# A change to a kernel

A Trainium2 kernel in raw Bass for eight cores. Each change is traced through the code before it is run; then its result is given, and at the end why.

## The inputs

From the reference program:

~~~python
D_MODEL = 1024
BATCH = 4
SEQ = 4096
DEPTH = 1
DEC_BATCH = 16
DEC_SEQ = 32
CHUNK = 64
GLA_HEADS = 4
GLA_DK = 128
GLA_DV = 256
GLA_KEY = GLA_HEADS * GLA_DK
GLA_VAL = GLA_HEADS * GLA_DV
GLA_RANK = 16
GLA_TAU = 16.0
CONV_DIM = D_MODEL
CONV_W = 3
D_FF = -(-8 * D_MODEL // (3 * 256)) * 256
N_MOD = 6
EPS = 1e-6
IN_SIZES = (GLA_KEY, GLA_KEY, GLA_VAL, GLA_VAL, GLA_RANK, CONV_DIM, CONV_DIM, CONV_DIM, D_MODEL, D_MODEL)
IN_DIM = sum(IN_SIZES)
def setup_inputs(seed: int = 0) -> dict:
    key = jax.random.key(seed)
    ks = jax.random.split(key, 24)
    f32 = jnp.float32
    D = D_MODEL
    def nrm(k, shape, scale):
        return jax.random.normal(k, shape, f32) * scale
    return {
        'x_prompt': nrm(ks[0], (BATCH, SEQ, D), 1.0),
        'x_sample': nrm(ks[1], (DEC_BATCH, DEC_SEQ, D), 1.0),
        'c_prompt': nrm(ks[2], (BATCH, D), 1.0),
        'c_sample': nrm(ks[3], (DEC_BATCH, D), 1.0),
        'state_gla': nrm(ks[4], (DEPTH, DEC_BATCH, GLA_HEADS, GLA_DK, GLA_DV), 0.5),
        'cache_conv': nrm(ks[5], (DEPTH, DEC_BATCH, CONV_W - 1, CONV_DIM), 1.0),
        'w_mod': nrm(ks[6], (DEPTH, D, N_MOD * D), 0.5 * D ** -0.5),
        'b_mod': nrm(ks[7], (DEPTH, N_MOD * D), 0.02),
        'norm1_g': 1.0 + nrm(ks[8], (DEPTH, D), 0.02),
        'w_in': nrm(ks[9], (DEPTH, D, IN_DIM), D ** -0.5),
        'w_alpha': nrm(ks[10], (DEPTH, GLA_RANK, GLA_KEY), GLA_RANK ** -0.5),
        'b_alpha': nrm(ks[11], (DEPTH, GLA_KEY), 0.02),
        'gla_norm_g': 1.0 + nrm(ks[12], (DEPTH, GLA_DV), 0.02),
        'w_gla_out': nrm(ks[13], (DEPTH, GLA_VAL, D), GLA_VAL ** -0.5),
        'conv_w': nrm(ks[14], (DEPTH, CONV_W, CONV_DIM), CONV_W ** -0.5),
        'conv_b': nrm(ks[15], (DEPTH, CONV_DIM), 0.02),
        'w_conv_out': nrm(ks[16], (DEPTH, CONV_DIM, D), CONV_DIM ** -0.5),
        'w_o': nrm(ks[17], (DEPTH, D, D), D ** -0.5),
        'norm2_g': 1.0 + nrm(ks[18], (DEPTH, D), 0.02),
        'w_ffn_in': nrm(ks[19], (DEPTH, D, 2 * D_FF), D ** -0.5),
        'w_ffn_out': nrm(ks[20], (DEPTH, D_FF, D), D_FF ** -0.5),
        'norm_f_g': 1.0 + nrm(ks[21], (D,), 0.02),
    }
~~~

## The kernel

This version passes the check below. Parts that the changes do not touch are left out, as marked.

~~~python
import itertools
import numpy as np
from contextlib import ExitStack
import concourse.bass as bass
import concourse.mybir as mybir
from concourse.bass_utils import run_bass_kernel_spmd
F32 = mybir.dt.float32
BF16 = mybir.dt.bfloat16
AF = mybir.ActivationFunctionType
ALU = mybir.AluOpType
AX = mybir.AxisListType
D = 1024
KT = 8
IN_DIM = 8208
DFF = 2816
NH = 4
EPS = 1e-6
O_Q, O_K, O_V, O_G, O_A, O_CB, O_CC, O_CH, O_GA, O_GB = 0, 512, 1024, 2048, 3072, 3088, 4112, 5136, 6160, 7184
# ... lines 19 to 21 left out
TP = 2048
TM = 2112
TX = 2114
GRP = [(0, 512), (512, 384), (896, 384), (1280, 384), (1664, 448)]
NG = 5
GTILES = [[0, 1, 2, 3], [4, 5, 6], [7, 8, 9], [10, 11, 12], [13, 14, 15, 16]]
TGRP = [g for g in range(NG) for _ in GTILES[g]]
NPB = 4
# ... lines 30 to 36 left out
class Reg:
    __slots__ = ("name", "lw", "rd", "ov")
    def __init__(self, name):
        self.name = name
        self.lw = None
        self.rd = []
        self.ov = []
# ... lines 44 to 46 left out
class Op:
    __slots__ = ("eng", "fn", "deps", "signal", "count", "dma", "dsem", "dval", "idx", "tag", "pos")
    def __init__(self, eng, fn, dma):
        self.eng = eng
# ... lines 51 to 57 left out
class Prog:
# ... lines 59 to 65 left out
    def op(self, eng, fn, reads=(), writes=(), dma=False, pe_acc=False):
# ... lines 67 to 117 left out
    def emit(self, nc, es, final_wait_eng="sp"):
        sems = {e: es.enter_context(nc.semaphore("s_" + e)) for e in self.ENGS}
        dsems = {e: [es.enter_context(nc.semaphore("d_%s%d" % (e, i))) for i in range(self.NDMA[e])]
# ... lines 121 to 133 left out
        def make(e):
            def body(eng):
                waited = {}
                for o in prog.ops[e]:
                    need = {}
                    for d in o.deps:
                        if d.dma:
                            s, v = d.dsem, d.dval
                        else:
                            s, v = sems[d.eng], d.count
# ... lines 144 to 148 left out
                    for k, (s, v) in need.items():
                        eng.wait_ge(s, v)
# ... lines 151 to 156 left out
                if e == final_wait_eng:
                    for e2 in prog.ENGS:
                        n = prog.ndma[e2]
                        for i in range(min(n, prog.NDMA[e2])):
                            cnt = (n - 1 - i) // prog.NDMA[e2] + 1
                            eng.wait_ge(dsems[e2][i], 16 * cnt)
# ... lines 163 to 165 left out
def build():
    nc = bass.Bass("TRN2", target_bir_lowering=False)
    P = Prog()
# ... lines 169 to 173 left out
    xp = din("xp", (NPB * 512, D))
# ... lines 175 to 200 left out
    with es:
        def sb(name, shape, dt=F32):
            return es.enter_context(nc.sbuf_tensor("sb_" + name, list(shape), dt))
        NW = 13
        wring = sb("wring", (128, NW, 1024), BF16)
        wregs = [Reg("w%d" % i) for i in range(NW)]
        held = set()
        wctr = [0]
        A0 = 0
        C0 = KT * TX * 2
        B0 = 17 * 4096
        D0 = B0 + KT * TM * 2
# ... lines 213 to 216 left out
        def view(off, nbytes, dt=BF16):
            v = arena[:, off // 2:(off + nbytes) // 2]
            return v if dt == BF16 else v.bitcast(F32)
        def mreg(name, ranges, grp_):
            r = Reg(name)
            regions.append((r, ranges, grp_))
            return r
        def fm_regs(name, off, nk, width, cols, grp_):
            return [[mreg("%s_%d_%d" % (name, k, i), [(off + (k * width + c0) * 2, off + (k * width + c0 + n) * 2)], grp_)
                     for i, (c0, n) in enumerate(cols)] for k in range(nk)]
        CH = [(i * 128, 128) for i in range(16)] + [(TP, 64)]
        hT = view(A0, KT * TX * 2).rearrange("p (k t) -> p k t", k=KT)
        r_hT = fm_regs("hT", A0, KT, TX, GRP, "hT")
        r_hTh = mreg("hTh", [(A0 + (k * TX + TM) * 2, A0 + (k * TX + TX) * 2) for k in range(KT)], "hT")
        xres = view(A0, 17 * 4096, F32).rearrange("p (n d) -> p n d", d=D)
        r_xres = [[mreg("xres%d_%d" % (i, hf), [(A0 + i * 4096 + hf * 2048, A0 + i * 4096 + hf * 2048 + 2048)], "xres") for hf in range(2)]
                  for i in range(17)]
        ucbT = view(C0, KT * TM * 2).rearrange("p (k t) -> p k t", k=KT)
        r_ucb = fm_regs("ucb", C0, KT, TM, GRP, "ucb")
        qdT = view(B0, NH * TM * 2).rearrange("p (h t) -> p h t", h=NH)
        r_qd = fm_regs("qd", B0, NH, TM, CH, "qk")
        kdT = view(B0 + NH * TM * 2, NH * TM * 2).rearrange("p (h t) -> p h t", h=NH)
        r_kd = fm_regs("kd", B0 + NH * TM * 2, NH, TM, CH, "qk")
        ogT = view(B0, KT * TM * 2).rearrange("p (k t) -> p k t", k=KT)
        r_og = [mreg("og%d" % i, [(B0 + (k * TM + c0) * 2, B0 + (k * TM + c0 + n) * 2) for k in range(KT)], "og") for i, (c0, n) in enumerate(CH)]
        h2T = view(B0, KT * TM * 2).rearrange("p (k t) -> p k t", k=KT)
        r_h2 = fm_regs("h2", B0, KT, TM, GRP, "h2")
        nfg = view(B0, 4096, F32)
        r_nfg = mreg("nfg", [(B0, B0 + 4096)], "nfg")
        mT = view(D0, KT * TM * 2).rearrange("p (k t) -> p k t", k=KT)
        r_mT = fm_regs("mT", D0, KT, TM, GRP, "mT")
        actT = view(D0, 11 * TM * 2).rearrange("p (k t) -> p k t", k=11)
        r_act = fm_regs("act", D0, 11, TM, GRP, "act")
        def ring(name, off, nbytes, n, grp_, dt=BF16):
            vs, rs = [], []
            for i in range(n):
                vs.append(view(off + i * nbytes, nbytes, dt))
# ... lines 254 to 264 stand in the diff
        r_S32 = [mreg("S32_%d" % h, [(D0 + 34816 + h * 1024, D0 + 34816 + (h + 1) * 1024)], "gla") for h in range(NH)]
        Sbf = view(D0 + 38912, 2048).rearrange("p (h v) -> p h v", h=NH)
        r_Sbf = [mreg("Sbf_%d" % h, [(D0 + 38912 + h * 512, D0 + 38912 + (h + 1) * 512)], "gla") for h in range(NH)]
        kdP, r_kdP = [], []
        for i in range(2):
            o_ = C0 + 22528 + i * 4096
            kdP.append(view(o_, 4096).rearrange("p (h t) -> p h t", h=NH))
# ... lines 272 to 280 stand in the diff
        Gbf, r_Gbf = ring("Gbf", C0 + 22528, 2048, NH, "fin")
        bcM, r_bcM = ring("bcM", D0, TM * 4, 2, "gate", F32)
        aT = view(D0 + 40960, TM * 2)
        r_aT = [mreg("aT%d" % i, [(D0 + 40960 + c0 * 2, D0 + 40960 + (c0 + n) * 2)], "gate") for i, (c0, n) in enumerate([(i * 512, 512) for i in range(4)] + [(TP, 64)])]
        gsg, r_gsg = ring("gsg", D0, 2048, 17, "gsg")
        gB1 = view(D0 + 34816, 8192, F32).rearrange("p (a d) -> p a d", a=2)
        r_gB1 = [mreg("gB1_%d" % i, [(D0 + 34816 + i * 4096, D0 + 34816 + (i + 1) * 4096)], "gB1") for i in range(2)]
        Sbfs = view(C0 + 17408, 4096).rearrange("p (s h v) -> p s h v", s=2, h=NH)
        r_Sbfs = [mreg("Sbfs%d" % s, [(C0 + 17408 + s * 2048, C0 + 17408 + (s + 1) * 2048)], "gla") for s in range(2)]
        s0s, r_s0s = ring("s0s", C0 + 21504, 4096, 2, "gla", F32)
        sTm, r_sTm = ring("sTm", D0 + 40960, 1024, 2, "gla")
        kdtm, r_kdtm = ring("kdtm", D0 + 43008, 1024, 2, "gla")
        ogb, r_ogb = ring("ogb", U0, 2048, 2, "gla")
        vtm, r_vtm = ring("vtm", U0 + 4096, 2048, 2, "gla")
        ojunk = view(U0 + 14336, 2048)
        r_ojunk = [mreg("ojunk%d" % h, [(U0 + 14336 + h * 512, U0 + 14336 + (h + 1) * 512)], "gla") for h in range(NH)]
        grow = view(U0, 8192, F32).rearrange("p (a d) -> p a d", a=2)
        r_grow = [mreg("grow%d" % i, [(U0 + i * 4096, U0 + (i + 1) * 4096)], "grow") for i in range(2)]
        ubr, r_ubr = ring("ubr", U0 + 8192, 2056, 2, "conv", F32)
        NU4 = 2 + GRP[4][1] - 64 + 34 * 2
        ub4 = view(U0 + 12304, NU4 * 4, F32)
        r_ub4 = mreg("ub4", [(U0 + 12304, U0 + 12304 + NU4 * 4)], "conv")
        xin, r_xin = ring("xin", U0, 4096, 4, "xin", F32)
        xin2, r_xin2 = ring("xinB", D0 + 21504, 4096, 4, "xin", F32)
        xin, r_xin = xin + xin2, r_xin + r_xin2
        for s_ in (9, 11, 0):
            xin.append(wring[:, s_:s_ + 2, :].rearrange("p a b -> p (a b)").bitcast(F32))
            r_xin.append(Reg("xinW%d" % s_))
            overlap(r_xin[-1], wregs[s_])
            overlap(r_xin[-1], wregs[s_ + 1])
        xnb_, r_xnb = ring("xnb", U0, 2048, 2, "late")
        tmpA, r_tmpA = ring("tmpA", U0 + 4096, 2048, 2, "late", F32)
        gB2 = view(U0 + 8192, 8192, F32).rearrange("p (a d) -> p a d", a=2)
        r_gB2 = [mreg("gB2_%d" % i, [(U0 + 8192 + i * 4096, U0 + 8192 + (i + 1) * 4096)], "late") for i in range(2)]
        for ia in range(len(regions)):
            ra, rga, ga_ = regions[ia]
            for ib in range(ia + 1, len(regions)):
                rb, rgb, gb_ = regions[ib]
                if ga_ != gb_ and any(l1 < h2 and l2 < h1 for (l1, h1) in rga for (l2, h2) in rgb):
                    overlap(ra, rb)
        wa = sb("wa", (128, KT, 16), BF16); r_wa = Reg("wa")
        walpha = sb("walpha", (16, 512), BF16); r_walpha = Reg("walpha")
        vecs = sb("vecs", (128, NV)); r_vecs = Reg("vecs")
        gn = sb("gn", (128, 256)); r_gn = Reg("gn")
        identf = sb("identf", (128, 128)); r_identf = Reg("identf")
        identb = sb("identb", (128, 128), BF16); r_identb = Reg("identb")
        maskT = sb("maskT", (128, 128)); r_maskT = Reg("maskT")
        maskS = sb("maskS", (64, 64)); r_maskS = Reg("maskS")
        rmask = sb("rmask", (128, 576)); r_rmask = Reg("rmask")
        flag = sb("flag", (128, 1)); r_flag = Reg("flag")
        cTf = sb("cTf", (128, KT, 3)); r_cTf = Reg("cTf")
        cTb = sb("cTb", (128, KT, 3), BF16); r_cTb = Reg("cTb")
        modT = sb("modT", (128, 4, KT, 3)); r_modT = [Reg("modT%d" % i) for i in range(4)]
        consts = sb("consts", (128, 4)); r_consts = Reg("consts")
        onesb = sb("onesb", (128, 1), BF16); r_onesb = Reg("onesb")
# ... lines 336 to 342 stand in the diff
        rstdo = sb("rstdo", (128, 2, 4)); r_rstdo = [Reg("rstdo%d" % i) for i in range(2)]
        prevS = sb("prevS", (128, KT, 4)); r_prevS = Reg("prevS")
        ulastS = sb("ulastS", (128, KT, 4)); r_ulastS = Reg("ulastS")
        ulastP = sb("ulastP", (128, KT, 2)); r_ulastP = Reg("ulastP")
        aTp = sb("aTp", (16, 2, 512), BF16); r_aTp = [Reg("aTp%d" % i) for i in range(2)]
        NT4 = 4
        tmpB = sb("tmpB", (128, NT4, 512)); r_tmpB = [Reg("tmpB%d" % i) for i in range(NT4)]
        psum = es.enter_context(nc.psum_tensor("psum", [128, 8, 512], F32))
        r_ps = [Reg("ps%d" % i) for i in range(8)]
        ps_ctr = [0]
        def newbank():
            i = ps_ctr[0] % 8
            ps_ctr[0] += 1
            return i
        def newpair():
            if ps_ctr[0] % 2:
                ps_ctr[0] += 1
            i = ps_ctr[0] % 8
            ps_ctr[0] += 2
            return i
        def psf(b):
            return psum[:, b, :]
        def psf2(b):
            return psum[:, b:b + 2, :].rearrange("p a b -> p (a b)")
        def psb(b):
            return psum[:, b, :].bitcast(BF16)
        sel = sb("sel", (3, 2, 128)); r_sel = Reg("sel")
        ctr = {}
        def rot(name, n):
            i = ctr.get(name, 0) % n
            ctr[name] = ctr.get(name, 0) + 1
            return i
        def dma(eng, out, in_, reads, writes):
            return P.op(eng, lambda e: e.dma_start(out=out, in_=in_), reads=reads, writes=writes, dma=True)
        def act(out, in_, func, reads, writes, bias=None, scale=None, accum_out=None):
            kw = {}
            if bias is not None:
                kw["bias"] = bias
            if scale is not None:
                kw["scale"] = scale
            if accum_out is not None:
                kw["accum_out"] = accum_out
            return P.op("act", lambda e: e.activation(out=out, in_=in_, func=func, **kw), reads=reads, writes=writes)
        def tt(out, in0, in1, op, reads, writes, eng="dve"):
            return P.op(eng, lambda e: e.tensor_tensor(out=out, in0=in0, in1=in1, op=op), reads=reads, writes=writes)
        def ts(out, in0, s1, s2, op0, op1, reads, writes, eng="dve"):
            if s2 is None:
                return P.op(eng, lambda e: e.tensor_scalar(out=out, in0=in0, scalar1=s1, scalar2=None, op0=op0), reads=reads, writes=writes)
            return P.op(eng, lambda e: e.tensor_scalar(out=out, in0=in0, scalar1=s1, scalar2=s2, op0=op0, op1=op1), reads=reads, writes=writes)
        def stt(out, in0, scalar, in1, op0, op1, reads, writes, eng="dve"):
            return P.op(eng, lambda e: e.scalar_tensor_tensor(out=out, in0=in0, scalar=scalar, in1=in1, op0=op0, op1=op1), reads=reads, writes=writes)
        def cp(out, in_, reads, writes, eng="dve"):
            return P.op(eng, lambda e: e.tensor_copy(out=out, in_=in_), reads=reads, writes=writes)
        def mm(out, lhsT, rhs, start, stop, reads, writes):
            return P.op("pe", lambda e: e.matmul(out, lhsT=lhsT, rhs=rhs, start=start, stop=stop), reads=reads, writes=writes)
        def tr(out, in_, ident, reads, writes):
            return P.op("pe", lambda e: e.transpose(out=out, in_=in_, identity=ident), reads=reads, writes=writes)
        class W:
# ... lines 401 to 403 left out
            def lhs(self, k):
                return wring[:, self.s, k * 128:(k + 1) * 128]
# ... lines 406 to 413 left out
        def wfm(part, i, after=()):
            s = wslot()
            dma("pool", wring[:, s, :], wfm_d[FM_OFF[part] + i], reads=after, writes=[wregs[s]])
            return W(s)
# ... lines 418 to 421 left out
        def run(g):
            for _ in g:
                pass
# ... lines 425 to 440 left out
        def spread(gens):
            todo = [[g, n, 0] for g, n in gens]
            while todo:
                e = min(todo, key=lambda x: (x[2] + 0.5) / x[1])
                try:
                    next(e[0])
                    e[2] += 1
                except StopIteration:
                    todo.remove(e)
# ... lines 450 to 471 left out
        mdregs = []
        def mod_fm_gen(parts, bank=newbank):
            for (pi, six, mi) in parts:
                for kk in range(8):
                    u = wfm("md", pi * 8 + kk)
                    b = bank()
                    for k in range(KT):
                        mm(psf(b)[:, 0:3], u.lhs(k), cTb[:, k, :], k == 0, k == KT - 1, [u.reg, r_cTb], [r_ps[b]])
                    col = V_BMOD + six * 8 + kk
                    ts(modT[:, mi, kk, :], psf(b)[:, 0:3], vecs[:, col:col + 1], None, ALU.add, None, [r_ps[b], r_vecs], [r_modT[mi]])
                    mdregs.append(u.reg)
                    yield
                if mi in (1, 3):
                    voff = V_N1 if mi == 1 else V_N2
                    for s_ in range(3):
                        stt(modT[:, mi, :, s_], modT[:, mi, :, s_], 1.0, vecs[:, voff:voff + 8], ALU.add, ALU.mult,
                            [r_modT[mi], r_vecs], [r_modT[mi]])
        def mod_tm_gen():
            cp(sel[0:3, 0, :], identf[0:3, 0:1].broadcast_to([3, 128]), [r_identf], [r_sel])
            cp(sel[0:3, 1, 0:32], identf[0:3, 1:2].broadcast_to([3, 32]), [r_identf], [r_sel])
            cp(sel[0:3, 1, 32:64], identf[0:3, 2:3].broadcast_to([3, 32]), [r_identf], [r_sel])
            for six, gB, r_gB, bo in ((2, gB1, r_gB1, 0), (5, gB2, r_gB2, D)):
                dma("sp", grow[0:3, 1, :], bcp_d[0:3, bo:bo + D], [], [r_grow[1]])
                for k in range(KT):
                    u = wrow(w_mod[k * 128:(k + 1) * 128, six * D:(six + 1) * D])
                    for hf in range(2):
                        mm(psf(6 + hf)[0:3, :], cTb[:, k, :], u.row(hf * 512, 512), k == 0, k == KT - 1, [r_cTb, u.reg], [r_ps[6 + hf]])
                    yield
                for hf in range(2):
                    tt(grow[0:3, 0, hf * 512:(hf + 1) * 512], psf(6 + hf)[0:3, :], grow[0:3, 1, hf * 512:(hf + 1) * 512], ALU.add, [r_ps[6 + hf], r_grow[1]], [r_grow[0]])
                yield
                for ty in range(2):
                    R = 128 if ty == 0 else 64
                    for hf in range(2):
                        b = 6 + hf
                        mm(psf(b)[0:R, :], sel[0:3, ty, 0:R], grow[0:3, 0, hf * 512:(hf + 1) * 512], True, True, [r_sel, r_grow[0]], [r_ps[b]])
                        act(gB[0:R, ty, hf * 512:(hf + 1) * 512], psf(b)[0:R, :], AF.Copy, [r_ps[b]], [r_gB[ty]])
                    yield
        xlast = [0]
        def norm_a(i, after=[]):
            tiles = blk_tiles(i)
            gi = rot("ssq", 4)
            n = len(tiles)
            c0, c1 = gi * 4, gi * 4 + n
            srcs = []
            for j, (src, R) in enumerate(tiles):
                xi = 8 + j if i == NPB + NG - 2 else rot("xin", 8)
                xlast[0] = xi
                xo = rot("xnP", 16) if i < NPB else 16 + rot("xnM", 11)
                dma("sp", xin[xi][0:R, :], src, after, [r_xin[xi]])
                srcs.append((xi, xo, R))
            xts[i] = [(xo, R) for (_, xo, R) in srcs]
            yield
            for j, (xi, xo, R) in enumerate(srcs):
                act(xnP[xo][0:R, :], xin[xi][0:R, :], AF.Square, [r_xin[xi]], [r_xnP[xo], r_ssq[gi]], accum_out=ssq[0:R, gi * 4 + j:gi * 4 + j + 1])
                yield
            act(rstd[:, c0:c1], ssq[:, c0:c1], AF.Ln, [r_ssq[gi], r_consts], [r_rstd[gi]], scale=1.0 / D, bias=consts[:, 0:1])
# ... lines 529 to 535 stand in the diff
            tiles = xts[i]
            np_ = sum(R for _, R in tiles if R == 128)
            ns = sum(R for _, R in tiles if R < 128)
            for kp in range(4):
                b = newbank()
                for kk in range(2):
                    k = kp * 2 + kk
                    c = 0
                    for (xo, R) in tiles:
# ... lines 545 to 550 stand in the diff
                    if ns:
                        runs += [(np_, 32, 1), (np_ + 32, 32, 2)]
                    for (c, n, seq) in runs:
# ... lines 554 to 605 stand in the diff
            for t in range(4):
                ki = pb * 4 + t
# ... lines 608 to 614 stand in the diff
            xs_ = [xts[j // 4][j % 4][0] for j in range(NT)]
            for h in range(NH):
                b = newpair()
                for hf in range(2):
                    for j in range(NT):
                        mm(psf(b + hf), kdtmP[j][:, h * 128:(h + 1) * 128], xnP[xs_[j]][:, hf * 512:(hf + 1) * 512], j == 0, j == NT - 1,
                           [r_kdtmP[j], r_xnP[xs_[j]]], [r_ps[b + hf]])
                        if j % 8 == 7:
                            yield
                    (act(Gbf[h][:, hf * 512:(hf + 1) * 512], psf(b + hf), AF.Copy, [r_ps[b + hf]], [r_Gbf[h]]) if hf else
                     cp(Gbf[h][:, hf * 512:(hf + 1) * 512], psf(b + hf), [r_ps[b + hf]], [r_Gbf[h]]))
            b = newbank()
            for h in range(NH):
                for j in range(NT):
                    mm(psf(b)[:, h:h + 1], kdtmP[j][:, h * 128:(h + 1) * 128], onesb[:, :], j == 0, j == NT - 1, [r_kdtmP[j], r_onesb], [r_ps[b]])
            cp(ksum[:], psf(b)[:, 0:4], [r_ps[b]], [r_ksum])
            yield
        def pre_final_a():
            for h in range(NH):
                b = newbank()
                for k in range(KT):
                    tr(psb(b)[:, k * 128:(k + 1) * 128], Gbf[h][:, k * 128:(k + 1) * 128], identb[:, :], [r_Gbf[h], r_identb], [r_ps[b]])
                tt(GT[:, :, h * 128:(h + 1) * 128], psb(b).rearrange("p (k d) -> p k d", k=KT), modT[:, 1, :, 0:1].broadcast_to([128, KT, 128]), ALU.mult,
                   [r_ps[b], r_modT[1]], [r_GT])
                yield
            b = newbank()
            ti = rot("tmpB", NT4)
            cp(tmpB[:, ti, :].rearrange("p (h d) -> p h d", h=NH), ksum[:].unsqueeze(2).broadcast_to([128, NH, 128]), [r_ksum], [r_tmpB[ti]])
            for h in range(NH):
                mm(psf(b)[:, h * 128:(h + 1) * 128], tmpB[:, ti, h * 128:(h + 1) * 128], identf[:, :], True, True, [r_tmpB[ti], r_identf], [r_ps[b]])
            for k in range(KT):
                stt(GT[:, k, :], psf(b), modT[:, 0, k, 0:1], GT[:, k, :], ALU.mult, ALU.add, [r_ps[b], r_modT[0], r_GT], [r_GT])
            yield
        def pre_final_b(wv):
            bs = [newbank() for _ in range(NH)]
            for k in range(KT):
                for h in range(NH):
                    mm(psf(bs[h])[:, 0:256], GT[:, k, h * 128:(h + 1) * 128], wv[k].row(h * 256, 256), k == 0, k == KT - 1, [r_GT, wv[k].reg], [r_ps[bs[h]]])
# ... lines 653 to 665 left out
        def gate_h(h):
            bi = h % 2
            for i, (c0, n) in enumerate(GG):
                ti = rot("tmpB", NT4)
# ... lines 670 to 674 left out
                P.op("dve", lambda e, c0=c0, n=n, m0=m0, ti=ti: e.tensor_tensor_scan(out=bcM[bi][:, c0:c0 + n], data0=rmask[:, m0:m0 + n], data1=tmpB[:, ti, 0:n],
                                                                                     initial=0.0, op0=ALU.mult, op1=ALU.add),
                     reads=[r_rmask, r_tmpB[ti]], writes=[r_bcM[bi]])
# ... lines 678 to 680 left out
        def qk_h(h, wq, wk):
            bi = h % 2
            for w_, OUT, r_OUT, is_q in ((wq, qdT, r_qd, True), (wk, kdT, r_kd, False)):
                for gi_, (c0, n) in enumerate(GRP):
# ... lines 685 to 687 left out
                    ti = rot("tmpB", NT4)
# ... lines 689 to 696 left out
        def g_gen(wg):
            for t in range(17):
                c0, R = tile_cols(t)
                g_ = TGRP[t]
                for hf in range(2):
# ... lines 702 to 704 left out
                    ti = rot("tmpB", NT4)
# ... lines 706 to 903 left out
        def cache_out(src, nrow, regs_src, dst, bank):
            for half in range(2):
# ... lines 906 to 909 left out
                ti = rot("tmpB", NT4)
# ... lines 911 to 913 left out
        def y_gen(bank):
            for c in range(KT):
                ws = [wfm("ga", c), wfm("go", c), wfm("gb", c), wfm("co", c)]
                for g, (c0, n) in enumerate(GRP):
                    prev = None
                    for i in range(2):
# ... lines 920 to 923 left out
                        ti = rot("tmpB", NT4)
# ... lines 925 to 941 left out
        def wo_gen(wo, filler):
            xv = [xnb_[0], xnb_[1]] + [tmpB[:, i, :].bitcast(BF16) for i in range(2)]
            xg = [r_xnb[0], r_xnb[1], r_tmpB[0], r_tmpB[1]]
            st = {}
# ... lines 946 to 957 left out
            def stats(t):
                R = tile_cols(t)[1]
                gi = rot("ssq", 4)
                sc = gi * 4
                xi = rot("xnb4", 4)
# ... lines 963 to 966 left out
            def scale(t):
                R = tile_cols(t)[1]
                xi, gi = st[t]
                ts(xv[xi][0:R, :], xres[0:R, t, :], rstd[0:R, gi * 4:gi * 4 + 1], None, ALU.mult, None, r_xres[t] + [r_rstd[gi]], [xg[xi]])
            def post(t):
                c0, R = tile_cols(t)
                g_ = TGRP[t]
                xi, gi = st[t]
                for (k0, nk, on_act) in ((0, 4, True), (4, 2, True), (6, 2, False)):
# ... lines 976 to 979 left out
                    for kk in range(nk):
                        k = k0 + kk
                        for (co, nn, seq) in ([(0, 128, 0)] if R == 128 else [(0, 32, 1), (32, 32, 2)]):
                            o_ = h2T[:, k, c0 + co:c0 + co + nn]
                            i_ = psb(b)[:, kk * 128 + co:kk * 128 + co + nn]
# ... lines 985 to 1001 left out
        def ffn1_gen(part):
            for j in range(11):
                jj = part * 11 + j
                w1, w2 = wfm("f1", jj), wfm("f1", 22 + jj)
                for g, (c0, n) in enumerate(GRP):
# ... lines 1007 to 1009 left out
                    ti = rot("tmpB", NT4)
# ... lines 1011 to 1014 left out
                    tt(actT[:, j, c0:c0 + n], psf(bu)[:, 0:n], tmpB[:, ti, 0:n], ALU.mult, [r_ps[bu], r_tmpB[ti]], [r_act[j][g]])
                    yield
        def ffn2_gen(part):
# ... lines 1018 to 1023 left out
            st = {}
            def final(t):
                R = tile_cols(t)[1]
                gi = st[t]
                stt(xres[0:R, t, :], xres[0:R, t, :], rstd[0:R, gi * 4:gi * 4 + 1], nfg[0:R, :], ALU.mult, ALU.mult, r_xres[t] + [r_rstd[gi], r_nfg], r_xres[t])
                dma("sp", y_dst(t), xres[0:R, t, :], r_xres[t], [])
            for t in range(17):
                c0, R = tile_cols(t)
                g_ = TGRP[t]
                ty = 0 if t < NPT else 1
                for hf in range(2):
                    b = newbank()
                    for j in range(11):
                        mm(psf(b)[0:R, :], actT[:, j, c0:c0 + R], us[j].row(hf * 512, 512), j == 0, j == 10, [r_act[j][g_], us[j].reg], [r_ps[b]])
                    ta = rot("tmpA", 2)
                    xr = xres[0:R, t, hf * 512:(hf + 1) * 512]
                    tt(tmpA[ta][0:R, 0:512], psf(b)[0:R, :], gB2[0:R, ty, hf * 512:(hf + 1) * 512], ALU.mult, [r_ps[b], r_gB2[ty]], [r_tmpA[ta]])
                    tt(xr, tmpA[ta][0:R, 0:512], xr, ALU.add, [r_tmpA[ta], r_xres[t][hf]], [r_xres[t][hf]])
                    if part == 1 and hf == 0 and t > 0:
                        final(t - 1)
                if part == 1:
                    gi = rot("ssq", 4)
                    sc = gi * 4
                    st[t] = gi
                    xi = rot("xnb", 2)
                    act(xnb_[xi][0:R, :], xres[0:R, t, :], AF.Square, r_xres[t], [r_xnb[xi], r_ssq[gi]], accum_out=ssq[0:R, sc:sc + 1])
                    act(rstd[0:R, sc:sc + 1], ssq[0:R, sc:sc + 1], AF.Ln, [r_ssq[gi], r_consts], [r_rstd[gi]], scale=1.0 / D, bias=consts[0:R, 0:1])
                    act(rstd[0:R, sc:sc + 1], rstd[0:R, sc:sc + 1], AF.Exp, [r_rstd[gi]], [r_rstd[gi]], scale=-0.5)
# ... lines 1052 to 1097 stand in the diff
        dma("sp", xin[ti][0:4, :], cc0_d[:, :], [], [r_xin[ti]])
        for c in range(KT):
            tr(psf(b)[:, c * 4:(c + 1) * 4], xin[ti][0:4, c * 128:(c + 1) * 128], identf[0:4, 0:4], [r_xin[ti], r_identf], [r_ps[b]])
        cp(prevS[:], psf(b)[:, 0:KT * 4].rearrange("p (c f) -> p c f", f=4), [r_ps[b]], [r_prevS])
        spread([(gate_a(), 5), (itertools.islice(state, 3), 3)])
        spread([(gate_h(0), 5), (state, 4)])
        wq = [wfm("q", h, [r_hT[0][1]]) for h in range(2)]
        for h in range(NH):
            if h + 1 < NH:
                interleave(qk_h(h, wq[h], wk[h]), gate_h(h + 1))
            else:
                interleave(qk_h(h, wq[h], wk[h]), pre_final_a())
            if h + 2 < NH:
                wq.append(wfm("q", h + 2))
        held.clear()
        for s in range(2):
            dma("sp", s0s[s].rearrange("p (h v) -> p h v", h=NH), s0_d[s].rearrange("h p v -> p h v"), [], [r_s0s[s]])
        for s in range(2):
            cp(Sbfs[:, s, :, :], s0s[s].rearrange("p (h v) -> p h v", h=NH), [r_s0s[s]], [r_Sbfs[s]])
            for h in range(NH):
                act(s0s[s][:, h * 256:(h + 1) * 256], s0s[s][:, h * 256:(h + 1) * 256], AF.Copy, [r_s0s[s], r_eb[h]], [r_s0s[s]], scale=eb[:, h, 16 + s:17 + s])
        wg = [wrow(w_in[k * 128:(k + 1) * 128, O_G:O_G + D]) for k in range(KT)]
        run(g_gen(wg))
        conv = conv_gen(mbank)
        next(conv)
        wv = []
        for k in range(KT):
            u = wrow(w_in[k * 128:(k + 1) * 128, O_V:O_V + D])
            held.add(u.s)
            wv.append(u)
        next(conv)
        next(conv)
        next(conv)
        next(conv)
        run(pre_final_b(wv))
        gla = gla_gen(wv)
        spread([(gla, 114), (conv, 75)])
# ... lines 1135 to 1157 left out
def prepare_inputs(ncores, x_prompt, x_sample, c_prompt, c_sample, state_gla, cache_conv, w_mod, b_mod, norm1_g,
# ... lines 1159 to 1161 left out
    half_tok = TP
# ... lines 1163 to 1170 left out
    bcp[:, 0:D] = np.broadcast_to(np.asarray(b_mod[0, 2 * D:3 * D], f), (128, D))
    bcp[:, D:2 * D] = np.broadcast_to(np.asarray(b_mod[0, 5 * D:6 * D], f), (128, D))
    bcp[:, 2 * D:3 * D] = np.broadcast_to(np.asarray(norm_f_g, f), (128, D))
    gnb = np.ascontiguousarray(np.broadcast_to(np.asarray(gla_norm_g[0], f), (128, 256)))
# ... lines 1175 to 1185 left out
    parts = []
    for nm, _ in FM_PARTS:
        if nm in cols:
            o, n = cols[nm]
            parts.append(_fm_tiles(wi[:, o:o + n]))
        elif nm == "go":
            parts.append(_fm_tiles(np.asarray(w_gla_out[0], f)))
        elif nm == "co":
            parts.append(_fm_tiles(np.asarray(w_conv_out[0], f)))
        elif nm == "f1":
            parts.append(_fm_tiles(np.asarray(w_ffn_in[0], f)))
        else:
            parts.append(_fm_tiles(np.concatenate([wm[:, 0:2 * D], wm[:, 3 * D:5 * D]], axis=1)))
    wfm = np.ascontiguousarray(np.concatenate(parts, axis=0))
    wa = np.ascontiguousarray(wi[:, O_A:O_A + 16].reshape(KT, 128, 16).transpose(1, 0, 2).reshape(128, KT * 16))
    shared = dict(wfm=wfm, wa=wa, w_mod=wm, w_in=wi, w_alpha=np.asarray(w_alpha[0], f), w_o=np.asarray(w_o[0], f),
                  w_ffn_out=np.asarray(w_ffn_out[0], f), vecs=vecs, gn=gnb, bcp=bcp, ident=ident, maskT=maskT, maskS=maskS, rmask=rmask)
    in_maps = []
    for c in range(ncores):
        sq, hf = c // 2, c % 2
# ... lines 1206 to 1212 stand in the diff
        m["flag"] = np.full((128, 1), float(hf), f)
        m["s0"] = np.ascontiguousarray(np.asarray(state_gla[0, 2 * c:2 * c + 2], f))
        m["cc0"] = np.ascontiguousarray(np.asarray(cache_conv[0, 2 * c:2 * c + 2], f).reshape(4, D))
        in_maps.append(m)
    return in_maps
def assemble(ncores, res):
    f = np.float32
    nseq = ncores // 2
    half_tok = TP
    y_prompt = np.zeros((nseq, 2 * half_tok, D), f)
    y_sample = np.zeros((2 * ncores, 32, D), f)
    sgp = np.zeros((1, nseq, NH, 128, 256), f)
    ccp = np.zeros((1, nseq, 2, D), f)
    sgs = np.zeros((1, 2 * ncores, NH, 128, 256), f)
    ccs = np.zeros((1, 2 * ncores, 2, D), f)
    for c in range(ncores):
        r = res[c]
        sq, hf = c // 2, c % 2
        y_prompt[sq, hf * half_tok:(hf + 1) * half_tok] = r["ym"]
        y_sample[2 * c:2 * c + 2] = np.asarray(r["ys"]).reshape(2, 32, D)
        if hf == 1:
            sgp[0, sq] = r["sp"]
            ccp[0, sq] = r["cp"]
# ... lines 1236 to 1247 left out
~~~

## The check

Each version is built for the chip and then run in the instruction-level simulator with its race detector on. The run must end, and the outputs must be finite and agree with the reference within bounds. A version can fail by a data race, a semaphore race, a deadlock, NaN or inf, wrong values, a read of memory that it has not written, or a refusal by the build. The simulator fills memory that was never written with NaN and refuses most reads of bytes that still belong to an earlier tile.

## Change 1, to the kernel above

~~~diff
--- before.py
+++ after.py
@@ -254,11 +254,11 @@
                 rs.append(mreg("%s%d" % (name, i), [(off + i * nbytes, off + (i + 1) * nbytes)], grp_))
             return vs, rs
         xnP, r_xnP = ring("xnP", B0, 2048, 16, "pre")
-        for o_, n_ in ((C0, 3), (C0 + 30720, 2), (D0 + 16384, 2), (D0 + 37888, 4)):
+        for o_, n_ in ((C0, 3), (C0 + 30720, 2), (D0 + 16448, 2), (D0 + 37888, 4)):
             xa, xb = ring("xnQ%d" % o_, o_, 2048, n_, "pre")
             xnP, r_xnP = xnP + xa, r_xnP + xb
         hTp, r_hTp = [], []
-        for c_ in (1536, 512, 1024):
+        for c_ in (0, 512, 1024, 1536):
             hTp.append(hT[:, :, c_:c_ + 512])
             r_hTp.append([mreg("hTp%d_%d" % (c_, k), [(A0 + (k * TX + c_) * 2, A0 + (k * TX + c_ + 512) * 2)], "pre") for k in range(KT)])
         S32 = view(D0 + 34816, 4096, F32).rearrange("p (h v) -> p h v", h=NH)
@@ -272,9 +272,18 @@
             r_kdP.append([mreg("kdP%d_%d" % (i, h), [(o_ + h * 1024, o_ + (h + 1) * 1024)], "pre") for h in range(NH)])
         bcP, r_bcP = [], []
         for i in range(2):
-            o_ = D0 + i * 8192
-            bcP.append(view(o_, 8192, F32).rearrange("p (h t) -> p h t", h=NH))
-            r_bcP.append([mreg("bcP%d_%d" % (i, h), [(o_ + h * 2048, o_ + (h + 1) * 2048)], "pre") for h in range(NH)])
+            o_ = D0 + i * 8208
+            bcP.append(view(o_, 8208, F32).rearrange("p (h t) -> p h t", h=NH))
+            r_bcP.append([mreg("bcP%d_%d" % (i, h), [(o_ + h * 2052, o_ + (h + 1) * 2052)], "pre") for h in range(NH)])
+        o_ = C0 + 34816
+        wam = view(o_, 256).rearrange("p (k c) -> p k c", k=KT)
+        r_wam = mreg("wam", [(o_, o_ + 256)], "pre")
+        shb = view(o_ + 256, 16)
+        r_shb = mreg("shb", [(o_ + 256, o_ + 272)], "pre")
+        bk = view(o_ + 288, 16, F32)
+        r_bk = mreg("bk", [(o_ + 288, o_ + 304)], "pre")
+        ba = view(o_ + 320, 4, F32)
+        r_ba = mreg("ba", [(o_ + 320, o_ + 324)], "pre")
         kdtmP, r_kdtmP = ring("kdtmP", C0 + 6144, 1024, 16, "pre")
         GT = view(C0 + 6144, 8192).rearrange("p (k d) -> p k d", k=KT)
         r_GT = mreg("GT", [(C0 + 6144, C0 + 6144 + 8192)], "fin")
@@ -336,7 +345,7 @@
         nbal = sb("nbal", (128, 4)); r_nbal = Reg("nbal")
         ssq = sb("ssq", (128, 16)); r_ssq = [Reg("ssq%d" % i) for i in range(4)]
         rstd = sb("rstd", (128, 16)); r_rstd = [Reg("rstd%d" % i) for i in range(4)]
-        nbP = sb("nbP", (128, 2, 4)); r_nbP = [Reg("nbP%d" % i) for i in range(2)]
+        car = sb("car", (128, NH)); r_car = Reg("car")
         ksum = sb("ksum", (128, 4)); r_ksum = Reg("ksum")
         eb = sb("eb", (128, NH, 18)); r_eb = [Reg("eb%d" % h) for h in range(NH)]
         ssqo = sb("ssqo", (128, 2, 4)); r_ssqo = [Reg("ssqo%d" % i) for i in range(2)]
@@ -529,7 +538,7 @@
             act(rstd[:, c0:c1], rstd[:, c0:c1], AF.Exp, [r_rstd[gi]], [r_rstd[gi]], scale=-0.5)
             yield
             for j, (xi, xo, R) in enumerate(srcs):
-                ts(xnP[xo][0:R, :], xin[xi][0:R, :], rstd[0:R, c0 + j:c0 + j + 1], None, ALU.mult, None, [r_xin[xi], r_rstd[gi]], [r_xnP[xo]])
+                ts(xnP[xo][0:R, :], xin[xi][0:R, :], rstd[0:R, c0 + j:c0 + j + 1], None, ALU.mult, None, [r_xin[xi], r_rstd[gi]], [r_xnP[xo]], eng='dve' if i < 3 else 'pool')
                 if j % 2 == 1:
                     yield
         def norm_b(i, dst, dregs, col0):
@@ -545,6 +554,15 @@
                         tr(psb(b)[:, kk * 512 + c:kk * 512 + c + R], xnP[xo][0:R, k * 128:(k + 1) * 128], identb[0:R, 0:R],
                            [r_xnP[xo], r_identb], [r_ps[b]])
                         c += R
+                if i < NPB:
+                    o_, i_ = dst[:, kp * 2:kp * 2 + 2, 0:512], psb(b).rearrange("p (k c) -> p k c", k=2)
+                    dr = [dregs[kp * 2], dregs[kp * 2 + 1]]
+                    if i < 2 and kp % 2:
+                        act(o_, i_, AF.Copy, [r_ps[b]], dr)
+                    else:
+                        cp(o_, i_, [r_ps[b]], dr)
+                    yield
+                    continue
                 for kk in range(2):
                     k = kp * 2 + kk
                     runs = [(0, np_, 0)]
@@ -554,52 +572,74 @@
                         o_ = dst[:, k, col0 + c:col0 + c + n]
                         i_ = psb(b)[:, kk * 512 + c:kk * 512 + c + n]
                         rr = [r_ps[b], r_modT[1], r_modT[0]]
-                        if kp == 0 or (kp == 2 and i % 2):
+                        if kp == 0 and i < NPB + 1:
                             act(o_, i_, AF.Identity, rr, [dregs[k]], scale=modT[:, 1, k, seq:seq + 1], bias=modT[:, 0, k, seq:seq + 1])
                         else:
                             ts(o_, i_, modT[:, 1, k, seq:seq + 1], modT[:, 0, k, seq:seq + 1], ALU.mult, ALU.add, rr, [dregs[k]])
                 yield
         def norm_t(i):
             if i < NPB:
-                return norm_b(i, hTp[i % 3], r_hTp[i % 3], 0)
+                return norm_b(i, hTp[i % 4], r_hTp[i % 4], 0)
             g = i - NPB
             return norm_b(i, hT, [r_hT[k][g] for k in range(KT)], GRP[g][0])
         def blk_tiles(i):
             if i < NPB:
-                return [(xp[((NPB - 1 - i) * 4 + j) * 128:((NPB - 1 - i) * 4 + j + 1) * 128, :], 128) for j in range(4)]
+                return [(xp[(i * 4 + j) * 128:(i * 4 + j + 1) * 128, :], 128) for j in range(4)]
             return [(xm[t * 128:(t + 1) * 128, :], 128) if t < NPT else (xs[:, :], 64) for t in GTILES[i - NPB]]
         xts = {}
+        def fold_a():
+            cp(shb, modT[:, 0, :, 0], [r_modT[0]], [r_shb])
+            tt(wam, wa[:], modT[:, 1, :, 0:1].broadcast_to([128, KT, 16]), ALU.mult, [r_wa, r_modT[1]], [r_wam])
+            b = newbank()
+            for k in range(KT):
+                mm(psf(b)[0:16, 0:1], wa[:, k, :], shb[:, k:k + 1], k == 0, k == KT - 1, [r_wa, r_shb], [r_ps[b]])
+            cp(ba[0:16, :], psf(b)[0:16, 0:1], [r_ps[b]], [r_ba])
+        def fold_h(h, wk):
+            b = newbank()
+            for k in range(KT):
+                mm(psf(b)[:, 0:1], wk[h].lhs(k), shb[:, k:k + 1], k == 0, k == KT - 1, [wk[h].reg, r_shb], [r_ps[b]])
+            cp(bk[:, h:h + 1], psf(b)[:, 0:1], [r_ps[b]], [r_bk])
+            wr = wring[:, wk[h].s, :].rearrange("p (k d) -> p k d", k=KT)
+            tt(wr, wr, modT[:, 1, :, 0:1].broadcast_to([128, KT, 128]), ALU.mult, [wk[h].reg, r_modT[1]], [wk[h].reg], eng="pool")
+        def halo():
+            for c in range(2):
+                tt(ulastP[:, :, c:c + 1], hTp[0][:, :, 1 - c:2 - c], modT[:, 1, :, 0:1], ALU.mult, r_hTp[0] + [r_modT[1]], [r_ulastP])
+            tt(hT[:, :, TM:TX], ulastP[:], modT[:, 0, :, 0:1].broadcast_to([128, KT, 2]), ALU.add, [r_ulastP, r_modT[0]], [r_hTh])
         def pre_gate(pb):
             st = pb % 2
             b = newbank()
             for k in range(KT):
-                mm(psf(b)[0:16, :], wa[:, k, :], hTp[pb % 3][:, k, :], k == 0, k == KT - 1, [r_wa, r_hTp[pb % 3][k]], [r_ps[b]])
-            cp(aTp[:, st, :], psf(b)[0:16, :], [r_ps[b]], [r_aTp[st]])
+                mm(psf(b)[0:16, :], wam[:, k, :], hTp[pb % 4][:, k, :], k == 0, k == KT - 1, [r_wam, r_hTp[pb % 4][k]], [r_ps[b]])
+            ts(aTp[:, st, :], psf(b)[0:16, :], ba[0:16, 0:1], None, ALU.add, None, [r_ps[b], r_ba], [r_aTp[st]])
+            if pb == 0:
+                P.op("dve", lambda e: e.memset(car[:], 0.0), writes=[r_car])
+            cp(bcP[st][:, :, 0:1], car[:].unsqueeze(2), [r_car], r_bcP[st])
             yield
-            for h in range(NH):
-                ti = rot("tmpB", NT4)
+            def scan(h):
+                P.op("dve", lambda e: e.tensor_tensor_scan(out=bcP[st][:, h, 1:513], data0=consts[:, 1:2].broadcast_to([128, 512]), data1=tmpB[:, h, :],
+                                                           initial=car[:, h:h + 1], op0=ALU.mult, op1=ALU.add),
+                     reads=[r_consts, r_tmpB[h], r_car], writes=[r_bcP[st][h]])
+            for h in range(NH):
                 b = newbank()
                 mm(psf(b), walpha[:, h * 128:(h + 1) * 128], aTp[:, st, :], True, True, [r_walpha, r_aTp[st]], [r_ps[b]])
-                act(tmpB[:, ti, :], psf(b), AF.Exp, [r_ps[b], r_nbal], [r_tmpB[ti]], scale=-1.0, bias=nbal[:, h:h + 1])
-                act(tmpB[:, ti, :], tmpB[:, ti, :], AF.Ln, [r_tmpB[ti], r_consts], [r_tmpB[ti]], bias=consts[:, 1:2])
-                P.op("dve", lambda e, h=h, ti=ti: e.tensor_tensor_scan(out=bcP[st][:, h, :], data0=consts[:, 1:2].broadcast_to([128, 512]), data1=tmpB[:, ti, :],
-                                                                        initial=0.0, op0=ALU.mult, op1=ALU.add),
-                     reads=[r_consts, r_tmpB[ti]], writes=[r_bcP[st][h]])
-                yield
-            if pb == 0:
-                ts(nbP[:, st, :], bcP[st][:, :, 511], -1.0 / 16, None, ALU.mult, None, r_bcP[st], [r_nbP[st]])
-            else:
-                stt(nbP[:, st, :], bcP[st][:, :, 511], -1.0 / 16, nbP[:, 1 - st, :], ALU.mult, ALU.add, r_bcP[st] + [r_nbP[1 - st]], [r_nbP[st]])
+                act(tmpB[:, h, :], psf(b), AF.Exp, [r_ps[b], r_nbal], [r_tmpB[h]], scale=-1.0, bias=nbal[:, h:h + 1])
+                if h % 2:
+                    act(tmpB[:, h - 1:h + 1, :], tmpB[:, h - 1:h + 1, :], AF.Ln, [r_tmpB[h - 1], r_tmpB[h], r_consts], [r_tmpB[h - 1], r_tmpB[h]], bias=consts[:, 1:2])
+                if h >= 2:
+                    scan(h - 2)
+                yield
+            scan(2)
+            scan(3)
+            cp(car[:].unsqueeze(2), bcP[st][:, :, 512:513], r_bcP[st], [r_car])
             yield
         def pre_keys(pb, wk):
             st = pb % 2
+            act(bcP[st][:, :, 0:512], bcP[st][:, :, 0:512], AF.Exp, r_bcP[st], r_bcP[st], scale=-1.0 / 16)
             for h in range(NH):
                 b = newbank()
                 for k in range(KT):
-                    mm(psf(b), wk[h].lhs(k), hTp[pb % 3][:, k, :], k == 0, k == KT - 1, [wk[h].reg, r_hTp[pb % 3][k]], [r_ps[b]])
-                ti = rot("tmpB", NT4)
-                act(tmpB[:, ti, :], bcP[st][:, h, :], AF.Exp, [r_bcP[st][h], r_nbP[st]], [r_tmpB[ti]], scale=1.0 / 16, bias=nbP[:, st, h:h + 1])
-                tt(kdP[st][:, h, :], psf(b), tmpB[:, ti, :], ALU.mult, [r_ps[b], r_tmpB[ti]], [r_kdP[st][h]])
+                    mm(psf(b), wk[h].lhs(k), hTp[pb % 4][:, k, :], k == 0, k == KT - 1, [wk[h].reg, r_hTp[pb % 4][k]], [r_ps[b]])
+                stt(kdP[st][:, h, :], psf(b), bk[:, h:h + 1], bcP[st][:, h, 0:512], ALU.add, ALU.mult, [r_ps[b], r_bk, r_bcP[st][h]], [r_kdP[st][h]])
                 yield
         def pre_ktm(pb):
             st = pb % 2
@@ -608,7 +648,7 @@
                 b = newbank()
                 for h in range(NH):
                     tr(psb(b)[:, h * 128:(h + 1) * 128], kdP[st][:, h, t * 128:(t + 1) * 128], identb[:, :], [r_kdP[st][h], r_identb], [r_ps[b]])
-                cp(kdtmP[ki], psb(b)[:, 0:512], [r_ps[b]], [r_kdtmP[ki]])
+                act(kdtmP[ki], psb(b)[:, 0:512], AF.Copy, [r_ps[b]], [r_kdtmP[ki]])
                 yield
         def pre_state():
             NT = NPB * 4
@@ -1052,46 +1092,61 @@
                 yield
             if part == 1:
                 final(16)
-        run(norm_a(0))
+        NBK = NPB + NG
+        nas = [None] * NBK
+        def begin(i, after):
+            if i < NBK and nas[i] is None:
+                nas[i] = norm_a(i, after)
+                next(nas[i])
+        begin(0, [])
+        md = mod_fm_gen([(0, 0, 0), (1, 1, 1)])
+        def take(g, n):
+            return run(itertools.islice(g, n))
+        take(md, 4)
+        run(nas[0])
         dma("pool", wa[:], wa_d.rearrange("p (k c) -> p k c", c=16), [], [r_wa])
         dma("pool", walpha[:], w_alpha[:, :], [], [r_walpha])
-        run(mod_fm_gen([(0, 0, 0), (1, 1, 1)]))
+        begin(1, [mdregs[3]])
+        take(md, 4)
+        run(norm_t(0))
+        take(md, 4)
+        run(nas[1])
+        take(md, 3)
+        run(norm_t(1))
+        run(md)
         wk = []
         for h in range(NH):
             u = wfm("k", h)
             held.add(u.s)
             wk.append(u)
-        NBK = NPB + NG
-        nas = [None] * NBK
-        def begin(i):
-            if i < NBK and nas[i] is None:
-                nas[i] = norm_a(i, ldafter[0])
-                next(nas[i])
-                ldafter[0] = [r_xin[xlast[0]]]
-        ldafter = [[mdregs[11]]]
-        begin(1)
-        begin(2)
-        run(norm_t(0))
-        cp(hT[:, :, TM:TX], hTp[0][:, :, 510:512], r_hTp[0], [r_hTh])
-        spread([(pre_gate(0), 6), (nas[1], 7)])
+        begin(2, [wk[0].reg])
+        begin(3, [])
         state = pre_state()
-        spread([(norm_t(1), 4), (pre_keys(0, wk), 4), (nas[2], 7)])
+        gates = [pre_gate(pb) for pb in range(NPB)] + [iter(())] * NBK
+        fold_a()
+        run(gates[0])
+        for h in range(NH):
+            fold_h(h, wk)
+        halo()
+        take(nas[2], 5)
+        next(gates[1])
         for s_ in range(0, NBK - 2):
-            parts = []
-            begin(s_ + 3)
-            begin(s_ + 4)
-            parts.append((norm_t(s_ + 2), 4))
-            if s_ + 3 < NBK:
-                parts.append((nas[s_ + 3], 7))
-            if 0 < s_ < NPB:
-                parts.append((pre_keys(s_, wk), 4))
-            if s_ + 1 < NPB:
-                parts.append((pre_gate(s_ + 1), 6))
+            parts = [(nas[s_ + 2], 3)]
+            if s_ < NPB:
+                parts = [(gates[s_ + 1], 5), (pre_keys(s_, wk), 4)] + parts
+            spread(parts)
+            begin(s_ + 4, [])
+            parts = [(norm_t(s_ + 2), 4)]
             if 0 <= s_ - 1 < NPB:
                 parts.append((pre_ktm(s_ - 1), 4))
-            if s_ >= NPB + 1:
+            if s_ + 3 < NBK:
+                parts.append((itertools.islice(nas[s_ + 3], len(blk_tiles(s_ + 3)) + 1), 5))
+            if s_ >= NPB:
                 parts.append((itertools.islice(state, 5), 5))
             spread(parts)
+            take(gates[s_ + 2], 1)
+        held.clear()
+        wk = [wfm("k", h, [r_hT[0][2]]) for h in range(NH)]
         setup_late()
         b = newbank()
         ti = rot("xin", 8)
@@ -1206,7 +1261,7 @@
         xseq = np.asarray(x_prompt[sq], f)
         m = dict(shared)
         m["xm"] = np.ascontiguousarray(xseq[hf * half_tok:(hf + 1) * half_tok])
-        m["xp"] = np.ascontiguousarray(xseq[0:half_tok])
+        m["xp"] = np.ascontiguousarray(xseq[0:half_tok][::-1])
         m["xs"] = np.ascontiguousarray(np.asarray(x_sample[2 * c:2 * c + 2], f).reshape(64, D))
         cs = np.stack([np.asarray(c_prompt[sq], f), np.asarray(c_sample[2 * c], f), np.asarray(c_sample[2 * c + 1], f)], axis=0)
         m["cT"] = np.ascontiguousarray(cs.reshape(3, KT, 128).transpose(2, 1, 0).reshape(128, KT * 3))
~~~

### Trace

1. The hunks, in order.
   - Pre-pass arena: `xnQ` moves to D0+16448. `hTp` has four 512-column slices instead of three. `bcP` is 513 wide. `wam`, `shb`, `bk` and `ba` go to C0+34816.
   - `nbP` becomes `car`.
   - The `norm_a` scaling goes to Pool for i >= 3.
   - `norm_b` copies the pre-pass blocks unmodulated.
   - `xp` is read forward by block, and the host reverses its rows.
   - `fold_a`, `fold_h` and `halo` are new.
   - `pre_gate` carries a running sum; `pre_keys` uses it.
   - `pre_ktm` evacuates on ACT.
   - The driver loop is rescheduled, and `wk` is reloaded after it.

2. Do the "pre" regions stay disjoint, since `overlap` is skipped inside one group? `bcP` ends at D0+16416 and `xnQ` runs D0+16448 to 20544. `xin2` starts at 21504, and the last `xnQ` runs 37888 to 46080. On the C0 side, `xnQ` ends at C0+34816, where `wam` starts. `ba` ends at C0+35140, while B0 is C0+35808. `kdtmP` holds C0+6144 to 22528 and `kdP` follows to 30720. All disjoint.

3. Does the reversed order compute the same decay? Column 0 of `bcP` takes `car`, and columns 1..512 take the scan seeded with `car`. Columns 0..511 are therefore exclusive sums over later tokens. `Exp` with -1/16 equals the old exp((b - total)/16). `car` takes column 512 before the in-place `Exp` of `pre_keys`. The memset at pb = 0 precedes its first read. Closed.

4. Does the halo match? Reversed row 0 is the last token. `hTp[0][:, :, 1 - c:2 - c]` gives T-2 at c = 0 and T-1 at c = 1, the old columns 510 and 511. Scale and shift follow from `modT`. Closed.

5. Is the fold legal and in order? `fold_h` reads the raw `wk` for `bk`, then Pool scales it in place, with both operands in SBUF. `stt` in `pre_keys` has one PSUM tensor input on VectorE, and the Trainium skill's PSUM page allows one. `wa` stays raw for later use because `wam` is separate, and `wk` is reloaded raw after the loop. Closed on the printed lines. The rule by which `Prog` keeps dependencies within one engine is left out, so no finding rests on it.

6. Do `norm_a` steps line up with the driver? A four-tile block yields once at the loads, four times at the squares and once after `Exp`. `begin` takes one, `take(nas[2], 5)` or the `islice` of n+1 takes the rest up to `Exp`, and the next trip finishes the scaling before `norm_t`. Slots: block 4 uses xin 0-3 after block 2 was scaled, block 6 uses 7, 0, 1 after block 4, block 7 uses the weight slots, and block 8 uses 2-5. Emission order is right in each case.

7. Do the gates line up? `gates[1]` starts after `gates[0]` has finished and `norm_t(1)` has run. At the end of trip 0, `gates[2]` starts after `pre_keys(0)` has read `bcP[0]`. In `pre_gate`, `scan(0)` follows the Ln of pair 0-1, and scans 2 and 3 follow the second Ln. Closed.

8. Does `state` still start after all of `kdtmP` is written? The guard was `if s_ >= NPB + 1:` and is now `if s_ >= NPB:`. `pre_ktm(s_ - 1)` for pb = 3 runs at s_ = 4. So at s_ = 4 one `spread` holds both `pre_ktm(3)`, which writes `kdtmP[12..15]`, and `state`, which reads all sixteen.

9. That trip, run by hand. Parts are norm_t(6) weight 4, pre_ktm(3) weight 4, nas[7] weight 5, state weight 5. The keys (done+0.5)/n start at 0.125, 0.125, 0.1, 0.1.
   - nas goes first (to 0.3).
   - state step 1 goes next: h = 0, hf = 0, j = 0..7, stopping at `if j % 8 == 7`. Those tiles were written by trips 1 and 2.
   - norm_t and pre_ktm go next (each to 0.375); pre_ktm emits t = 0, which is `kdtmP[12]`.
   - nas goes again (to 0.5).
   - state step 2, at key 0.3, is next: j = 8..15. It emits matmuls whose `lhsT` is `kdtmP[13]`, `[14]` and `[15]`.
   - pre_ktm reaches t = 1, which is `kdtmP[13]`, only at key 0.375.

10. Could the tracker repair this? Each op's dependencies come from earlier ops. The matmul finds no writer for `r_kdtmP[13..15]`, and the later ACT copies become writes after reads. PE therefore consumes bytes within C0+19456 to C0+22528 before any copy reaches them.

11. Does some earlier writer fill those bytes? `xnQ` at C0 stops at C0+6144, `kdP` begins at C0+22528, and `ucb`, `s0s`, `GT` and `Sbfs` belong to later phases. Among the printed lines before that trip, none writes there. The bytes hold the simulator's NaN fill, and NaN enters the h = 0, hf = 0 accumulation in PSUM, then `Gbf[0]` and, through the transposes, `GT`. A zero `flag` would not remove NaN by multiplication.

12. A second place in the same trip: PSUM banks. State takes a pair b, b+1 at key 0.1 and copies b+1 out in its fifth step, at key 0.9. In between, norm_t and pre_ktm take eight `newbank` slots, all at keys up to 0.875. The seventh is b, already evacuated at state step 3. The eighth is b+1, so the last pre_ktm transposes overwrite the finished hf = 1 sum before its copy. That would give wrong values even with `kdtmP` filled.

13. Weighing: the early read of step 9 is fixed by emission order, so it holds on every schedule, and it comes before the bank overwrite. No race is expected there, because the tracker orders the late copy behind the matmul. The forecast is that unwritten `kdtmP` tiles put NaN into the prompt state; the nearest alternative is that it is reported as a read of unwritten memory.

Verdict before the run: it produces NaN or inf (chance of passing: 4 in 100).

### Result

The version read memory that it had not written, or went out of bounds.

~~~text
RuntimeError: Attempt to read data for sbuf tensor sb_arena (id: 7) accessed memory that's uninitialized
~~~

## Trying a fix

Step 9 found it: the uninitialized bytes reported in `sb_arena` fit `kdtmP[13..15]`, read by `state` before `pre_ktm(3)` writes them. The guard `if s_ >= NPB:` set it off. Starting `state` one trip later also removes the bank overwrite of step 12.

~~~diff
--- before.py
+++ after.py
@@ -1142,5 +1142,5 @@
             if s_ + 3 < NBK:
                 parts.append((itertools.islice(nas[s_ + 3], len(blk_tiles(s_ + 3)) + 1), 5))
-            if s_ >= NPB:
+            if s_ >= NPB + 1:
                 parts.append((itertools.islice(state, 5), 5))
             spread(parts)
~~~

`pre_ktm(3)` finishes in trip 4, so all sixteen tiles are written before `state` starts in trip 5. Its 17 steps split as 10 in the loop, then 3 and 4 in the unchanged later spreads. In trip 5 only the four banks of `norm_t(7)` come between a pair's opening and its copy. The remaining risk is a later fault that the abort hid, such as a race around the `wk` reload; that weighs little. Chance of passing: 83 in 100.

The patched version passed the check.

The run confirms the guard as the fault and cures it: `state` now starts in trip 5, after `pre_ktm(3)`; the patched version was not run on a chip. It gives up the overlap of `state` with trip 4, and the rest of the change stays. A `spread` of its own for `state`, after that trip's, would be another place, not run. No run tested the bank overwrite of step 12 alone.

## Why change 1 failed

The case turns on emission order: a tracker that orders each operation after earlier ones cannot make a reader wait for a copy emitted later. The order of emission is in the printed code, and the message reports the unwritten read in `sb_arena`; that `Prog` looks only at earlier operations is inferred, since the lines of its `op` are left out. Before the change, `state` began one trip after `pre_ktm(3)`, and that protected these lines. On a chip the matmul would take whatever those bytes held, so the result would be wrong there too.

The trace in hindsight. The cause was found, but the predicted symptom was not: the simulator stopped at the read. Steps 8 to 10 decided it, and the keys 0.1, 0.3 and 0.375 recount as stated. Step 11, "NaN enters the h = 0, hf = 0 accumulation", and step 13, "put NaN into the prompt state", are false for this run: the message reports an uninitialized read, which step 13 named only as the alternative. Step 12's bank count holds on paper: eight `newbank` calls follow the pair, and the eighth is b+1, before its copy at 0.9 (not run). The patched version lacks it: only the four `norm_t(7)` banks fall in that interval in trip 5. Step 5 leaves part of `Prog`'s tracking open, because its lines are left out; steps 10 and 13 rely on that tracking without a printed line for it.

To carry over. When a change moves a consumer generator earlier or its producer later, check that the write of each tile the consumer reads is still emitted before the read. Where the two share a `spread`, compute the interleaving keys, and do the same for each bank the consumer still holds.
